# A change to a kernel

A Trainium2 kernel in raw Bass. Each change is traced through the code before it is run; then its result is given, and at the end why.

## The inputs

From the reference program:

~~~python
D_MODEL = 1024
BATCH = 1
SEQ = 512
DEPTH = 1
CHUNK = 64
EPS = 1e-6
POOL_WINDOWS = (2, 4, 8, 16)
POOL_WIDTH = D_MODEL
POOL_GROUP = POOL_WIDTH // len(POOL_WINDOWS)
LRU_WIDTH = D_MODEL
LRU_BLOCKS = 16
LRU_BLOCK = LRU_WIDTH // LRU_BLOCKS
CONV_WIDTH = 4
LRU_C = 8.0
SB_HEADS = 8
SB_HEAD_DIM = 128
SB_WIDTH = SB_HEADS * SB_HEAD_DIM
Q_BLOCK = 128
N_BRANCH = 3
IN_COLS = POOL_WIDTH + LRU_WIDTH + 3 * SB_WIDTH + N_BRANCH * D_MODEL
D_FF = ((8 * D_MODEL + 3 * 256 - 1) // (3 * 256)) * 256
DEPTH_2 = 2
HEAD_DIM = 64
MOBA_HEADS = 8
MOBA_BLOCK = 256
MOBA_TOPK = 3
MOBA_QCHUNK = 16
DIFF_HEADS = 4
DIFF_HEAD_DIM = 64
DIL_HEADS = 8
DIL_CONFIGS = ((128, 1), (512, 4), (2048, 16))
DIL_BLOCK = 128
MLA_HEADS = 4
MLA_Q_RANK = 256
MLA_KV_RANK = 128
MLA_NOPE_DIM = 128
MLA_ROPE_DIM = 64
MLA_V_DIM = 128
ROPE_THETA = 10000.0
REL_BUCKETS = 32
REL_MAX_DIST = 1024
N_BIAS_HEADS = MOBA_HEADS + DIFF_HEADS + DIL_HEADS
D_FF_2 = 2816
CONV_WIDTH_2 = 3
NEG = -1e30
def setup_inputs(seed=0):
    out = dict(first_inputs(seed))
    for name, value in second_inputs(seed + 1).items():
        if name != "x":
            out[name + "_2"] = value
    return out
def setup_inputs(seed=0):
    import zlib
    import numpy as np
    out = dict(_drawn_inputs(seed))
    spreads = {}
    factors = {'norm_mix': 3.035,
     'b_gate': 8.0,
     'b_rg': 8.0,
     'b_ig': 8.0,
     'q_norm': 8.0,
     'k_norm': 8.0,
     'norm_ffn': 3.776,
     'even_norm1_2': 4.173,
     'diff_subln_2': 5.131,
     'odd_norm1_2': 8.0,
     'mla_q_norm_2': 8.0,
     'mla_kv_norm_2': 8.0,
     'ffn_norm_2': 3.43,
     'ffn_conv_b_2': 4.972}
    for name, (base, spread) in spreads.items():
        noise = np.random.default_rng([zlib.crc32(name.encode()), seed]).standard_normal(out[name].shape)
        drawn = base * np.exp(spread * noise) if base else spread * noise
        out[name] = __import__('jax').numpy.asarray(drawn.astype(out[name].dtype))
    for name, factor in factors.items():
        out[name] = (out[name] * factor).astype(out[name].dtype)
    return out
~~~

## The kernel

This version passes the check below. Parts that the changes do not touch are left out, as marked.

~~~python
from contextlib import ExitStack
import math
import numpy as np
import concourse.bass as bass
from concourse import mybir
F32 = mybir.dt.float32
F32R = mybir.dt.float32r
ALU = mybir.AluOpType
ACT = mybir.ActivationFunctionType
AX = mybir.AxisListType
P = 128
S = 512
D = 1024
KT = D // P
NB = S // P
# ... lines 16 to 19 left out
CHUNK = KT * 2 * P
DOWN = HALF * P
NEG = -1e30
# ... lines 23 to 38 left out
STAGES = [("qk", 8, 0), ("v", 4, 0), ("mix", len(MIX), 0), ("out", 4, 0), ("ffn0", FT, 0), ("down0", 16, 1),
          ("eqk", 4, 0), ("ev", 4, 0), ("mq", 4, 0), ("eout", 4, 0), ("ffn1", FT, 0), ("down1", 16, 1),
          ("oqk", 6, 0), ("ov", 2, 0), ("mla", 2, 0), ("oout", 4, 0), ("ffn2", FT, 0), ("down2", 16, 1)]
BASE, WHERE, COUNT = {}, {}, {name: count for name, count, _ in STAGES}
_n, _in = 0, [0, 0]
for _name, _count, _kind in STAGES:
    BASE[_name], WHERE[_name] = _n, _in[_kind]
    _n, _in[_kind] = _n + _count, _in[_kind] + _count
CHUNKS = _n
MAIN, DOWNS = _in
UNITS = [(kind, n, u) for kind, pairs in (("diff", 4), ("moba", 4), ("dil", 4), ("mla", 2)) for n in range(pairs)
# ... lines 50 to 62 stand in the diff
                  ("b_ig", 8), ("lru_lambda", 8), ("qk_norm", 16), ("norm_ffn", 8), ("even_norm", 8),
                  ("odd_norm", 8), ("mla_q_norm", 2), ("mla_kv_norm", 1), ("ffn_norm", 16), ("final", 8),
                  ("ffn_b", 2 * FT), ("ffn_w", 6 * FT), ("subln", 8), ("one_scale", 16), ("even_scale", 16),
                  ("odd_scale", 12), ("subln_factor", 8), ("edge", 64), ("eps", 1)]:
# ... lines 67 to 69 left out
def program(nc, wmain, wdown, xin, cols_in, mats_in, rg_in, rope_in, onehot_in, add_in, rel_in, lam_in, out, table):
# ... lines 71 to 78 left out
    raw = place("raw", [P, 2, CHUNK])
    wh = place("w_high", [P, 2, CHUNK], F32R)
    wl = place("w_low", [P, 2, CHUNK], F32R)
    xT = place("x_residual", [P, KT, S])
    mla_qk_at = top[0]
    xh = place("x_high", [P, KT, S], F32R)
    xl = place("x_low", [P, KT, S], F32R)
    cols = place("columns", [P, NCOL])
    mats = place("matrices", [P, 8, P])
    ones, ident, negtri, negones, negmask, mask01, small_rot, pick = (mats[:, j, :] for j in range(8))
    rstd = place("rstd", [P, S])
    tmpa = place("temp_a", [P, 2, S])
    tmpb = place("temp_b", [P, 2, S])
    gs = place("gate_scaled", [P, 2, S])
# ... lines 93 to 99 left out
    qk = over("qk", [P, 16, S], 0)
# ... lines 101 to 126 left out
    yt = over("y_tokens", [P, NB, D], 24)
    tq = over("probs", [P, NB, S], 32)
    pts = over("probs_t", [P, 2, S], 36)
    qs = over("q_stage", [P, 2, S], 38)
    bt = over("bias", [P, 2, S], 40)
    rope = over("rope", [P, 2, S], 42)
    mla_qk = place("mla_qk", [P, KT, S], at=mla_qk_at)
# ... lines 134 to 152 left out
    dss = small[:, 24:40].rearrange("p (q h) -> p q h", q=NB)
# ... lines 154 to 162 left out
    with ExitStack() as ctx:
        names = {}
        def sem(name):
            if name not in names:
                names[name] = ctx.enter_context(nc.semaphore(name))
            return names[name]
        bank = [ctx.enter_context(nc.psum_tensor(f"bank{b}", [P, S], F32)) for b in range(8)]
        raw_landed = [sem("raw_landed_0"), sem("raw_landed_1")]
        high_ready, low_ready = sem("high_ready"), sem("low_ready")
# ... lines 172 to 176 left out
        class Steps:
            def __init__(self, eng, semaphore):
                self.eng, self.semaphore, self.n, self.here = eng, semaphore, 0, 0
            def __call__(self, instruction):
# ... lines 181 to 183 left out
                self.eng.wait_ge(self.semaphore, self.n)
        def repeat(eng, rounds, steps=None, per=0):
# ... lines 186 to 196 left out
        def col(name, k, n=1):
            if type(k) is int:
                return cols[:, COLS[name] + k:COLS[name] + k + n]
            return cols[:, bass.ds(k + COLS[name], n)]
        def tile(t, k, n=1):
# ... lines 202 to 207 stand in the diff
        @block.sync
        def _(sp_):
            def stream(name, count, down):
                source, width = (wdown, DOWN) if down else (wmain, CHUNK)
                n0, at = BASE[name], WHERE[name]
                def load(i, c):
# ... lines 214 to 216 left out
                    sp_.dma_start(raw[:, c, 0:width], src).then_inc(raw_landed[c], 16)
# ... lines 218 to 223 left out
            first, second = slice(0, CHUNK // 2), slice(CHUNK // 2, CHUNK)
            def load_x(n):
                sp_.dma_start(xT[:, 2 * n:2 * n + 2, :], xin[:, 2 * n:2 * n + 2, :]).then_inc(x_landed[n], 16)
            sp_.dma_start(raw[:, 0, first], wmain[0, :, first]).then_inc(begin_landed[0], 16)
# ... lines 228 to 230 left out
            sp_.dma_start(raw[:, 0, second], wmain[0, :, second]).then_inc(raw_landed[0], 16)
            load_x(2)
            load_x(3)
            sp_.dma_start(raw[:, 1, first], wmain[1, :, first]).then_inc(begin_landed[1], 16)
            sp_.dma_start(raw[:, 1, second], wmain[1, :, second]).then_inc(raw_landed[1], 16)
# ... lines 236 to 248 left out
        def _(pe):
            def products(target, stationary, moving, start=True, stop=True, arrive=None):
                n = len(stationary)
                for k, ((sh, sl), (mh, ml)) in enumerate(zip(stationary, moving)):
                    if arrive and k % arrive[2] == 0:
                        piece(arrive[0], arrive[1], k // arrive[2])
                    pe.matmul(target, sh, ml, start=start and k == 0, stop=False)
                    pe.matmul(target, sh, mh, start=False, stop=False)
                    last = pe.matmul(target, sl, mh, start=False, stop=stop and k == n - 1)
                return last
            def weights(c, j, kts=KT, width=2 * P, at=0):
                w = [slice(at + k * width + j * P, at + k * width + (j + 1) * P) for k in range(kts)]
                return [(wh[:, c, s], wl[:, c, s]) for s in w]
            def acts(h, l, first=0, kts=KT):
                return [(h[:, first + k, :], l[:, first + k, :]) for k in range(kts)]
# ... lines 264 to 269 left out
            def norm_sum(v):
                pe.wait_ge(sem("squares_ready"), v + 1)
                pe.matmul(bank[7][:, :], ones, tmpb[:, 0, :], start=True, stop=True).then_inc(sem("sums_ready"), 1)
# ... lines 273 to 278 left out
            def both_columns(c, x, read, target, ready, x_ready, at, n):
                for j in range(2):
                    pe.wait_ge(sem(read), at + j + 1)
                for k in range(KT):
# ... lines 283 to 285 left out
                    for j in range(2):
                        last = products(bank[target + j][:, :], weights(c, j)[k:k + 1], x[k:k + 1],
                                        start=k == 0, stop=k == KT - 1)
                        if k == KT - 1:
                            last.then_inc(sem(ready), 1)
            def feature_major(name, chunks, x, ready, read, free_after, x_ready, norm=None, first=0):
# ... lines 292 to 295 left out
                def tiles(i, n, c, j):
                    pe.wait_ge(sem(read), i * 4 + (2 * n + j + 1))
                    products(bank[first + 2 * c + j][:, :], weights(c, j), x,
                             arrive=None if j else (i * 2, n0 + n, 2)).then_inc(sem(ready), 1)
                both_columns(0, x, read, first, ready, x_ready, 0, n0)
                if norm:
                    norm_sum(norm)
                tiles(0, 1, 1, 0)
                tiles(0, 1, 1, 1)
                for i in repeat(pe, chunks // 2 - 1):
# ... lines 306 to 312 stand in the diff
                n0 = BASE[name]
                for i in repeat(pe, chunks // 2):
                    for c in range(2):
                        w = [(wh[:, c, k * S:(k + 1) * S], wl[:, c, k * S:(k + 1) * S]) for k in range(KT // 2)]
                        for b in range(NB):
                            if c == 0:
                                pe.wait_ge(sem(read), i * 4 + (b + 1))
                            tokens = slice(b * P, (b + 1) * P)
                            last = products(bank[b][:, :],
                                            [(h[:, tokens], l[:, tokens]) for h, l in x[4 * c:4 * c + 4]], w,
# ... lines 323 to 328 stand in the diff
                    pe.wait_ge(sem(s), v)
                if free:
                    pe.wait_ge(sem(free[0]), free[1])
                credit(read0, 2)
                credit(read1, 2)
                n0 = BASE[name]
                def part(i, n, c, x, read, x_ready=None):
                    if x_ready:
                        both_columns(c, x, read, 2 * c, ready, x_ready, at, n0 + 2 * n + c)
                        return
                    for j in range(2):
                        pe.wait_ge(sem(read), i * 2 + (at + 2 * n + j + 1))
                        products(bank[2 * c + j][:, :], weights(c, j), x,
                                 arrive=None if j else (i * 2, n0 + 2 * n + c, 2)).then_inc(sem(ready), 1)
                part(0, 0, 0, x0, read0, x0_ready)
                if norm:
                    norm_sum(norm)
                    pe.wait_ge(sem(free[0]), free[1] + 2)
# ... lines 347 to 350 left out
            def down(name, x, ready, read, free_after, x_ready, n):
# ... lines 352 to 355 left out
                def column(i, j):
                    pe.wait_ge(sem(read), i * 2 + (n * (KT + 2) + j + 1))
                    for c in range(2):
                        pe.wait_ge(sem(x_ready), n * FT + (c + 1) * HALF)
                        products(bank[j][:, :], weights(c, 0, HALF, P), x[c * HALF:(c + 1) * HALF],
                                 start=c == 0, stop=c == 1, arrive=(i * 4, n0 + 2 * j + c, 3))\
                            .then_inc(sem(ready), 1)
# ... lines 363 to 368 left out
            def last_column(chunk0, x, ready, read):
                def half(h, c, ks, **kw):
# ... lines 371 to 389 left out
                pe.wait_ge(sem(read), 2 * (KT + 2) + KT)
                half(0, 0, every, stop=False, arrive=(0, chunk0, 3))
                half(0, 1, every, start=False, arrive=(0, chunk0 + 1, 3)).then_inc(sem(ready), 1)
                half(1, 0, every, stop=False)
                sums(0)
                half(1, 1, slice(0, 4), start=False, stop=False)
                spread(0)
                half(1, 1, slice(4, HALF), start=False).then_inc(sem(ready), 1)
                sums(1)
                spread(1)
            def scores(g, b):
                kind, m, u = UNITS[g]
                n = (b + 1) * P
                q = slice(b * P, n)
                if b == 0:
# ... lines 405 to 421 stand in the diff
                if 2 * g + b // 2:
                    pe.wait_ge(sem("pt_odd" if b % 2 else "pt_even"), 2 * g + b // 2)
                for k in range(b + 1):
                    last = pe.transpose(bank[4 + b % 2][:, k * P:(k + 1) * P], tq[:, b, k * P:(k + 1) * P], ident)
                last.then_inc(sem("t_ready"), 1)
            def values(g, b):
                kind, m, u = UNITS[g]
                pe.wait_ge(sem("pt_odd" if b % 2 else "pt_even"), 2 * g + b // 2 + 1)
                if b == 0 and g:
                    pe.wait_ge(sem("y_read"), g)
# ... lines 432 to 437 left out
            def attend(first, end):
                for b in range(NB):
                    scores(first, b)
                fill(first, 0)
                for g in range(first, end):
                    for b in range(NB):
                        transposes(g, b)
                        if g + 1 < end:
                            scores(g + 1, b)
                        if (g, b) != (first, 0):
                            fill(g, b)
                        if b:
# ... lines 450 to 464 stand in the diff
                                stop=k == KT - 1)
                if k == KT - 1:
                    last.then_inc(sem("spare_ready"), 1)
            def out_product(name, half, t, k, target):
                n = 2 * half + t // 4
                if t % 4 == 0:
# ... lines 471 to 479 stand in the diff
                pe.matmul(spare(("rot", n)), small_rot, qk[:, 11 + n, :], start=True, stop=True)\
                  .then_inc(sem("spare_ready"), 1)
            def mla_query(j, k):
# ... lines 483 to 489 stand in the diff
            def mla_key(j):
                if j == 0:
                    chunk(0, BASE["mla"] + 1)
                products(spare(("uk", j)), weights(1, j, 1), [(ch[2], cl[2])]).then_inc(sem("spare_ready"), 1)
            def mla_value(b):
                tokens = slice(b * P, (b + 1) * P)
                products(spare(("uv", b)), [(ch[2][:, tokens], cl[2][:, tokens])],
                         [(wh[:, 1, 4 * P:8 * P], wl[:, 1, 4 * P:8 * P])]).then_inc(sem("spare_ready"), 1)
            def fill(g, b):
# ... lines 499 to 503 left out
                elif g == 9:
                    target = spare(("eturn", b))
                    pe.wait_ge(sem("y_token"), b + 1)
                    turn(target, 4 + b).then_inc(sem("spare_ready"), 1)
# ... lines 508 to 521 left out
                elif g == MLA:
                    target = spare(("oturn", b))
                    if b == 0:
                        pe.wait_ge(sem("y_read"), MLA)
                    turn(target, b).then_inc(sem("spare_ready"), 1)
                else:
                    t = 2 * (g - MLA - 1) + b // 2
                    first_half("oout", t, b % 2 * 2)
# ... lines 530 to 557 stand in the diff
                pe.wait_ge(sem("square_low"), t + 1)
                if t == 0:
                    pe.wait_ge(sem("exact_ready"), 2)
                for n, part in enumerate((sqh, sql)):
                    last = pe.matmul(bank[4][0:16, :], pick_r[:, 15 - t:31 - t], part[:, t % 4, :],
                                     start=t == 0 and n == 0, stop=t == 15 and n == 1)
                last.then_inc(sem("qk_sum"), 1)
            mixed = acts(xh, xl)
# ... lines 566 to 772 left out
            def ffn(n, v):
                paired(f"ffn{n}", FT, acts(xh, xl), acts(xh, xl), "f_ready", "f_scaled", "f_prod", [],
                       x0_ready=("xl_ready", KT * v), norm=v, at=n * (FT + 2),
                       free=(("out_read", "eo_read", "oo_read")[n], 10))
# ... lines 777 to 783 left out
            token_major("ev", 4, acts(xh, xl), "ev_ready", "ev_read", [("eqk_read", 12), ("token_copied", 2)])
            pe.wait_ge(sem("ev_read"), 12)
            attend(0, DIL)
            project_out("eout", "eo_ready", "eo_read", DIL, 0)
            ffn(1, 3)
            feature_major("oqk", 6, acts(xh, xl), "oqk_ready", "oqk_read", [], ("xl_ready", KT * 4), norm=4,
# ... lines 790 to 800 stand in the diff
            project_out("oout", "oo_ready", "oo_read", len(UNITS), 4)
            ffn(2, 5)
        @block.gpsimd
        def _(pool):
            def low(i, n, c, width=S):
                pool.wait_ge(high_ready, i + (n + 1))
                for p in range(PIECES):
                    part = slice(p * width, min((p + 1) * width, CHUNK if width == S else DOWN))
                    pool.tensor_tensor(wl[:, c, part], raw[:, c, part], wh[:, c, part].bitcast(F32),
                                       ALU.subtract).then_inc(low_ready, 1)
# ... lines 811 to 821 left out
                            low(i * 2, n0 + 2 * down + c, c)
            def query(g):
                kind, n, u = UNITS[g]
                half = slice(64 * u, 64 * u + 64)
# ... lines 826 to 834 stand in the diff
                    pool.wait_ge(sem("rope_staged"), 2 * n + u + 1)
                    pool.tensor_copy(qs[:, u, :], mla_qk[:, 2 * n + u, :]).then_inc(sem("q_staged"), 1)
                else:
                    first = {"moba": 0, "diff": 8, "dil": 0}[kind] + n
                    pool.tensor_copy(qs[half, u:u + 1, :], qk[half, first:first + 1, :]).then_inc(sem("q_staged"), 1)
                pool.wait_ge(sem("q_staged"), g + 1)
                if g >= 2:
                    pool.wait_ge(sem("s_read"), 4 * (g - 1))
                row = {"moba": 2 * n + u, "diff": 8 + n, "dil": 12 + 2 * n + u, "mla": MASK_ROW}[kind]
# ... lines 844 to 846 left out
                pool.dma_start(bt[:, u, :], src).then_inc(sem(f"bias_landed_{u}"), 16)
            def begin(g, lows, ready, ready_at, free, zeroed):
                pool.wait_ge(low_ready, PIECES * lows)
                pool.wait_ge(sem("d_read"), free)
                pool.wait_ge(sem(ready), ready_at)
                for u in range(2):
                    pool.memset(qs[64 - 64 * u:P - 64 * u, u, :], 0.0).then_inc(sem("qs_zero"), 1)
                    pool.wait_ge(sem("qs_zero"), zeroed + u + 1)
                if g == DIL:
                    for u in range(2):
                        pool.memset(gs[64 - 64 * u:P - 64 * u, u, :], 0.0).then_inc(sem("qs_zero"), 1)
# ... lines 858 to 860 left out
            for c in range(2):
                for p in range(PIECES):
                    part = slice(p * S, (p + 1) * S)
                    pool.wait_ge(sem("begin_high") if p < 2 else high_ready, c + 1)
# ... lines 865 to 904 left out
        def _(act):
            step = Steps(act, sem("act_step"))
            def refill(c, n, i=0, width=CHUNK):
                if type(i) is not int:
                    act.wait_ge(raw_landed[c], i * 8 + 16 * (n // 2 + 1))
                else:
                    act.wait_ge(raw_landed[c], 16 * ((i + n) // 2 + 1))
                act.activation(wh[:, c, 0:width], raw[:, c, 0:width], ACT.Copy).then_inc(high_ready, 1)
# ... lines 913 to 944 left out
            def ffn(n, v, gain, g0):
# ... lines 946 to 948 left out
                for i in repeat(act, FT // 2):
# ... lines 950 to 964 left out
                    for j in range(2):
                        act.wait_ge(sem("f_prod"), i * 2 + (n * (FT + 2) + j + 3))
                        act.activation(tile(ah, i * 2 + j), tmpb[:, j, :], ACT.Copy).then_inc(sem("f_high"), 1)
# ... lines 968 to 974 left out
            def last_deviations():
                act.preload_act_table(ACT.Sqrt)
                act.wait_ge(sem("square_added"), KT * 6 - 2)
                for h, tokens in enumerate(token_halves):
# ... lines 979 to 982 left out
                    act.activation(last_std[:, 2 * h:2 * h + 2], bank[3][:, 2 * h:2 * h + 2], ACT.Sqrt,
                                   bias=col("eps", 0), scale=1.0 / D).then_inc(sem("std_ready"), 1)
            def exponent(g, b):
                u, n = UNITS[g][2], (b + 1) * P
                act.wait_ge(sem("s_read"), 4 * g + b + 1)
                act.activation(tq[:, b, 0:n], tq[:, b, 0:n], ACT.Exp, bias=nm[:, u, b:b + 1], scale=-1.0,
                               accum_out=rs[:, u, b:b + 1]).then_inc(sem("p_ready"), 1)
            def copy_even(g, b):
                act.wait_ge(sem("t_ready"), 4 * g + b + 1)
                if 4 * g + b >= 2:
# ... lines 993 to 1001 stand in the diff
                    exponent(first, b)
                for g in range(first, end):
                    for b in range(NB):
                        if b % 2 == 0:
# ... lines 1006 to 1043 stand in the diff
                        mla_copy(("uq", 3 + at // 2), qk[:, 11 + at // 2, :], scale=192 ** -0.5)
                    elif at in (8, 10, 12, 14):
                        mla_copy(("uq", at // 2 - 4), mla_qk[:, at // 2 - 4, :], scale=192 ** -0.5)
                    elif 15 <= at < 19:
                        mla_copy(("uk", at - 15), mla_qk[:, at - 11, :])
                    elif 19 <= at < 23:
                        mla_copy(("uv", at - 19), vt[:, at - 19, S:2 * S])
            def project_out(name, ready, read, v, gain, g0, turned):
# ... lines 1052 to 1060 stand in the diff
                act.wait_ge(sem(ready), KT)
                refill(1, BASE[name] + 5)
            def begin(c):
                act.wait_ge(begin_landed[c], 16)
                act.activation(wh[:, c, 0:CHUNK // 2], raw[:, c, 0:CHUNK // 2], ACT.Copy).then_inc(sem("begin_high"), 1)
            def finish(c):
                act.wait_ge(raw_landed[c], 16)
                act.activation(wh[:, c, CHUNK // 2:CHUNK], raw[:, c, CHUNK // 2:CHUNK], ACT.Copy)\
                    .then_inc(high_ready, 1)
# ... lines 1070 to 1074 left out
            def squares(*tiles):
                for t in tiles:
                    act.activation(qk[:, 8 + t, :], xT[:, t, :], ACT.Square).then_inc(sem("x_square"), 1)
# ... lines 1078 to 1093 left out
            act.activation(exact[:, :, :], mats[:, 1:5, :], ACT.Copy).then_inc(sem("exact_ready"), 1)
# ... lines 1095 to 1121 left out
                    act.wait_ge(sem("token_copied"), 1)
# ... lines 1123 to 1256 left out
            act.wait_ge(sem("oqk_read"), 16)
            for t in range(3):
                if t == 2:
                    act.wait_ge(sem("c_sum"), 1)
                act.activation(tmpb[:, t % 2, :], qk[:, 8 + t, :], ACT.Square).then_inc(sem("c_square"), 1)
# ... lines 1262 to 1273 left out
        def _(dve):
            step = Steps(dve, sem("dve_step"))
# ... lines 1276 to 1318 left out
                dve.tensor_copy(token_rstd, bank[source][:, 0:NB]).then_inc(sem("token_copied"), 1)
                dve.wait_ge(sem("token_copied"), n)
# ... lines 1321 to 1358 left out
            def ffn(n, v, gain, g0):
                inverse(v)
                for i in repeat(dve, FT // 2, step, 2 if n else 0):
# ... lines 1362 to 1365 left out
                    if n:
                        for j in range(2):
# ... lines 1368 to 1373 left out
                            dve.scalar_tensor_tensor(a[:, 2:S], gs[:, j, 0:S - 2], col("ffn_w", i * 2 + (k + j)),
                                                     a[:, 2:S], ALU.mult, ALU.add).then_inc(sem("f_conv"), 1)
# ... lines 1376 to 1380 left out
                    for j in range(2):
                        dve.wait_ge(sem("f_high"), i * 2 + (n * FT + j + 1))
                        dve.tensor_tensor(tile(al, i * 2 + j), tmpb[:, j, :], tile(ah, i * 2 + j).bitcast(F32),
                                          ALU.subtract).then_inc(sem("f_low"), 1)
                    dve.wait_ge(sem("f_low"), i * 2 + (n * FT + 2))
                residual("d_ready", "d_read", v + 1, gain, g0, n)
            def shifted(g, b):
                u, n = UNITS[g][2], (b + 1) * P
                dve.wait_ge(sem(f"bias_landed_{u}"), 16 * (g // 2 + 1))
                dve.wait_ge(sem("s_ready"), 4 * g + b + 1)
# ... lines 1391 to 1397 stand in the diff
                dve.wait_ge(sem("t_ready"), 4 * g + b + 1)
                if 4 * g + b >= 2:
                    dve.wait_ge(sem("pv_done"), 4 * g + b - 1)
                dve.tensor_copy(pts[:, 1, 0:(b + 1) * P], bank[5][:, 0:(b + 1) * P]).then_inc(sem("pt_odd"), 1)
            def blocks(t, n=P):
                return t.rearrange("p (b n) -> p b n", b=NB)
            def normalised(g):
# ... lines 1405 to 1407 left out
                if kind != "diff":
                    dh, c = (P, (4 + 2 * n + u) * P) if kind == "mla" else (64, n * P + 64 * u)
                    dve.tensor_tensor(yt[:, :, c:c + dh], blocks(bank[6][:, 0:NB * dh]),
                                      rd[:, u, :].unsqueeze(2).to_broadcast([P, NB, dh]), ALU.mult)\
                       .then_inc(sem("y_read"), 1)
                    return
                if u:
                    step(dve.tensor_scalar(rd[:, 1, :], rd[:, 1, :], nlam, None, ALU.mult))
                dve.tensor_tensor(blocks((tmpa, tmpb)[u][:, 0, :]), blocks(bank[6][:, :]),
                                  rd[:, u, :].unsqueeze(2).to_broadcast([P, NB, P]), ALU.mult)\
                   .then_inc(sem("y_read"), 1)
                if u:
                    dve.wait_ge(sem("y_read"), g + 1)
                    y, w = yt[:, :, (4 + n) * P:(5 + n) * P], blocks(tmpa[:, 1, :])
# ... lines 1422 to 1434 stand in the diff
                for g in range(first, end):
                    for b in range(NB):
                        if b % 2:
# ... lines 1438 to 1474 stand in the diff
                elif g == 8:
# ... lines 1476 to 1482 stand in the diff
                elif DIL <= g < MLA:
                    at = 4 * (g - DIL) + b
# ... lines 1485 to 1500 stand in the diff
                dve.wait_ge(sem("xh_ready"), t + 1)
                dve.scalar_tensor_tensor(xl[:, t, :], xT[:, t, :], col("norm_mix", t), xh[:, t, :].bitcast(F32),
                                         ALU.mult, ALU.subtract).then_inc(sem("xl_ready"), 1)
            for t in range(1, KT):
                dve.wait_ge(sem("x_square"), t + 1)
                step(dve.tensor_tensor(tmpb[:, 0, :], tmpb[:, 0, :] if t > 1 else qk[:, 8, :], qk[:, 8 + t, :], ALU.add))
            dve.sem_inc(sem("squares_ready"), 1)
            inverse(0)
            def lambdas():
                dve.wait_ge(inputs_landed, 4 * 16)
                for k in range(2):
                    step(dve.tensor_tensor(tmpa[:, 0, 0:64], lamb[:, 2 * k, :], lamb[:, 2 * k + 1, :], ALU.mult))
                    dve.tensor_reduce(lam2[:, k:k + 1], tmpa[:, 0, 0:64], AX.X, ALU.add).then_inc(sem("lambda_sums"), 1)
# ... lines 1514 to 1720 left out
            dve.wait_ge(sem("c_sum"), 3)
# ... lines 1722 to 1764 left out
def _constants():
    p = np.arange(P)
    upper = (p[None, :] > p[:, None]).astype(np.float32)
    rot = np.zeros((P, P), np.float32)
# ... lines 1769 to 1772 left out
    mats = np.stack([np.ones((P, P)), np.eye(P), -(p[:, None] >= p[None, :]).astype(np.float32),
                     -np.ones((P, P)), np.where(upper > 0, 0.0, NEG), upper, rot, np.tile(p == 15, (P, 1))], axis=1).astype(np.float32)
    freq = (np.float32(10000.0) ** (-np.arange(32, dtype=np.float32) / np.float32(32))).astype(np.float32)
    angle = (np.arange(S, dtype=np.float32)[None, :] * freq[:, None]).astype(np.float32)
    rope = np.stack([np.tile(np.cos(angle), (4, 1)), np.tile(np.sin(angle), (4, 1))], axis=1).astype(np.float32)
# ... lines 1778 to 1782 left out
    add = np.stack([causal] * 12 + [dilated] * 8 + [causal]).astype(np.float32)
# ... lines 1784 to 1787 left out
def _layout(x, norm_mix, w_in, b_gate, w_pool, pool_scale, conv_w, conv_b, w_rg, b_rg, w_ig, b_ig, lru_lambda,
# ... lines 1789 to 1796 left out
    uq = mla_w_uq_2[0].reshape(2 * P, 4, 192)
    uq = np.concatenate([uq[:, :, :P].reshape(2 * P, -1), uq[:, :, P:].reshape(2 * P, -1)], axis=1)
# ... lines 1799 to 1816 left out
    mats, rope, onehot, add, edge = _constants()
# ... lines 1818 to 1854 left out
~~~

## The check

Each version is built for the chip and then run in the instruction-level simulator with its race detector on. The run must end, and the outputs must be finite and agree with the reference within bounds. A version can fail by a data race, a semaphore race, a deadlock, NaN or inf, wrong values, a read of memory that it has not written, or a refusal by the build. The simulator fills memory that was never written with NaN and refuses most reads of bytes that still belong to an earlier tile. The race detector takes semaphore waits and drains, with what follows from them, as order. Queue order serves between TensorE's matmuls and transposes, except in the row-tile case below; on another engine it does not order a compute instruction's write after an earlier compute instruction's read, whatever the distance. It also counts as data races, when nothing orders them, two engines on one PSUM bank and 32-partition quadrant, reads included; two matmuls from different row tiles of one tiling mode into one bank and quadrant; and two Pool instructions in which different Q7 cores both read or both write the same 16 partitions, the cores being counted from each operand's start partition. A wait on an engine's compute instruction covers its earlier compute instructions. Most reads of SBUF or PSUM bytes last written under another tensor's name are refused, padding included.

## Change 1, to the kernel above

~~~diff
--- before.py
+++ after.py
@@ -50,13 +50,15 @@
          for u in range(2)]
 MOBA, DIL, MLA = 8, 16, 24
 SPARE = {}
-for _use in ([("mq", t) for t in range(8)] + [("eturn", t) for t in range(4)] + [("eout", t) for t in range(8)]
+for _use in ([("mq", t) for t in range(8)] + [("eturn", t) for t in range(4)] + [("eout", t) for t in range(6)]
              + [("rot", 0), ("uq", 4), ("uq", 5), ("rot", 1), ("rot", 2)] + [("uq", j) for j in range(4)]
              + [("uk", j) for j in range(4)] + [("uv", b) for b in range(4)]
-             + [("oturn", t) for t in range(4)] + [("oout", t) for t in range(8)]):
+             + [("oturn", t) for t in range(4)] + [("oout", t) for t in range(6)]):
     SPARE[_use] = len(SPARE)
-TURN_BANK = (4, 5, 7, 6)
-OUT_BANK = (2, 3, 0, 1, 4, 5, 6, 7)
+SPARE_BANK = {use: (7, 2)[n % 2] for use, n in SPARE.items()}
+SCORES = ((0, 0), (1, 0), (0, P), (3, 0))
+TURN_BANK = (3, 0, 1, 6)
+OUT_BANK = (7, 2, 3, 0, 1, 6, 4, 5)
 COLS = {}
 _at = 0
 for _name, _k in [("norm_mix", 8), ("b_gate", 24), ("pool_scale", 8), ("conv_w", 32), ("conv_b", 8), ("b_rg", 8),
@@ -202,6 +204,13 @@
             if type(k) is int:
                 return t[:, k, :]
             return t[:, bass.ds(k, 1), :].rearrange("p a s -> p (a s)")
+        def spare_bank(use):
+            return bank[SPARE_BANK[use]][:, :]
+        def spare_read(use):
+            return sem(f"spare_read_{SPARE[use] % 2}")
+        def spare_free(eng, *uses):
+            for use in uses:
+                eng.wait_ge(spare_read(use), SPARE[use] // 2 + 1)
         def cut(k, n):
             return slice(k, k + n) if type(k) is int else bass.ds(k, n)
         block = ctx.enter_context(nc.Block())
@@ -306,7 +315,7 @@
                     for c in range(2):
                         for j in range(2):
                             tiles(i, 2 + c, c, j)
-            def token_major(name, chunks, x, ready, read, free_after):
+            def token_major(name, chunks, x, ready, read, free_after, behind_first=None):
                 for s, v in free_after:
                     pe.wait_ge(sem(s), v)
                 credit(read, 4)
@@ -323,6 +332,8 @@
                                             start=c == 0, stop=c == 1, arrive=None if b else (i * 2, n0 + c, 1))
                             if c == 1 or b == NB - 1:
                                 last.then_inc(sem(ready), 1)
+                            if behind_first and c == 0 and b == 0:
+                                behind_first()
             def paired(name, chunks, x0, x1, ready, read0, read1, free_after, x0_ready=None, x1_ready=None,
                        norm=None, at=0, free=None):
                 for s, v in free_after:
@@ -405,17 +416,19 @@
                     pe.wait_ge(sem("q_staged"), g + 1)
                     if kind == "mla":
                         pe.wait_ge(sem("rope_staged"), g - MLA + 1)
-                if g:
-                    pe.wait_ge(sem("s_read"), 4 * (g - 1) + b + 1)
+                read = (4 * g - 1, 4 * g - 2, 4 * g + 1, 4 * g)[b]
+                if read > 0:
+                    pe.wait_ge(sem("s_read"), read)
+                target = bank[SCORES[b][0]][:, SCORES[b][1]:SCORES[b][1] + n]
                 if kind == "mla":
                     if g == MLA and b == 0:
-                        pe.wait_ge(sem("spare_read"), SPARE["uv", 3] + 1)
+                        spare_free(pe, ("uv", 2), ("uv", 3))
                         pe.wait_ge(sem("roped"), 3)
-                    pe.matmul(bank[b][:, 0:n], qs[:, u, q], mla_qk[:, 4 + 2 * m + u, 0:n], start=True, stop=False)
-                    last = pe.matmul(bank[b][:, 0:n], gs[:, u, q], qk[:, 11, 0:n], start=False, stop=True)
+                    pe.matmul(target, qs[:, u, q], mla_qk[:, 4 + 2 * m + u, 0:n], start=True, stop=False)
+                    last = pe.matmul(target, gs[:, u, q], qk[:, 11, 0:n], start=False, stop=True)
                 else:
                     k = {"moba": 4, "diff": 12, "dil": 4}[kind] + m
-                    last = pe.matmul(bank[b][:, 0:n], qs[:, u, q], qk[:, k, 0:n], start=True, stop=True)
+                    last = pe.matmul(target, qs[:, u, q], qk[:, k, 0:n], start=True, stop=True)
                 last.then_inc(sem("s_ready"), 1)
             def transposes(g, b):
                 pe.wait_ge(sem("p_ready"), 4 * g + b + 1)
@@ -450,15 +463,15 @@
                             values(g, b - 1)
                     values(g, NB - 1)
             def spare(use):
-                if SPARE[use]:
-                    pe.wait_ge(sem("spare_read"), SPARE[use])
-                return bank[7][:, :]
+                if SPARE[use] > 1:
+                    pe.wait_ge(spare_read(use), SPARE[use] // 2)
+                return spare_bank(use)
             def turn(target, t):
                 for b in range(NB):
                     last = pe.transpose(target[:, b * P:(b + 1) * P], yt[:, b, t * P:(t + 1) * P], ident)
                 return last
             def moba_product(t, k):
-                target = spare(("mq", t)) if k == 0 else bank[7][:, :]
+                target = spare(("mq", t)) if k == 0 else spare_bank(("mq", t))
                 if t % 2 == 0 and k % 2 == 0:
                     piece(0, BASE["mq"] + t // 2, k // 2)
                 last = products(target, weights(t // 2 % 2, t % 2)[k:k + 1], acts(xh, xl)[k:k + 1], start=k == 0,
@@ -471,9 +484,11 @@
                     piece(0, BASE[name] + n, k)
                 w = slice(k * S + t % 4 * P, k * S + (t % 4 + 1) * P)
                 h, l = YS[name, half]
-                return products(target, [(wh[:, n % 2, w], wl[:, n % 2, w])], [(h[k], l[k])], start=k == 0, stop=k == 3)
+                whole = t >= 6
+                return products(target, [(wh[:, n % 2, w], wl[:, n % 2, w])], [(h[k], l[k])],
+                                start=k == 0 and not (whole and half), stop=k == 3 and not (whole and not half))
             def first_half(name, t, k):
-                last = out_product(name, 0, t, k, spare((name, t)) if k == 0 else bank[7][:, :])
+                last = out_product(name, 0, t, k, spare((name, t)) if k == 0 else spare_bank((name, t)))
                 if k == 3:
                     last.then_inc(sem("spare_ready"), 1)
             def rotate(n):
@@ -483,7 +498,7 @@
                 if j == 4 and k == 0:
                     pe.wait_ge(sem("cl_ready"), 3)
                     chunk(0, BASE["mla"])
-                last = products(spare(("uq", j)) if k == 0 else bank[7][:, :], weights(0, j, 2, 6 * P)[k:k + 1],
+                last = products(spare(("uq", j)) if k == 0 else spare_bank(("uq", j)), weights(0, j, 2, 6 * P)[k:k + 1],
                                 [(ch[k], cl[k])], start=k == 0, stop=k == 1)
                 if k:
                     last.then_inc(sem("spare_ready"), 1)
@@ -530,28 +545,21 @@
                     first_half("oout", t, b % 2 * 2 + 1)
             def project_out(name, ready, read, units, turned):
                 first, heads = YT[name, 1], 2 if name == "eout" else 1
-                free = (("pt_even", 2 * units), ("pt_odd", 2 * units), ("spare_read", SPARE[name, 5] + 1), ("y_read", units))
+                pe.wait_ge(sem("s_read"), 4 * units)
                 for h in range(4):
                     if h == 3:
                         for t in (6, 7):
-                            pe.wait_ge(sem("s_read"), 4 * units)
+                            pe.wait_ge(sem("pt_odd" if t % 2 else "pt_even"), 2 * units)
                             for k in range(4):
-                                last = out_product(name, 0, t, k, bank[t - 6][:, :])
-                            last.then_inc(sem("spare_ready"), 1)
+                                out_product(name, 0, t, k, bank[OUT_BANK[t]][:, :])
                     pe.wait_ge(sem("y_read"), units - heads * (3 - h))
-                    pe.wait_ge(sem(free[h][0]), free[h][1])
                     turn(bank[TURN_BANK[h]], first + h).then_inc(sem("turned"), 1)
                 credit(read, 4)
-                for k in range(4):
-                    pe.wait_ge(sem("turn_read"), turned + k + 1)
-                    for t in range(4):
-                        if k == 0 and t >= 2:
-                            pe.wait_ge(sem("spare_read"), SPARE[name, 4 + t] + 1)
-                        last = out_product(name, 1, t, k, bank[OUT_BANK[t]][:, :])
-                        if k == 3:
-                            last.then_inc(sem(ready), 1)
-                for t in range(4, KT):
+                spare_free(pe, (name, 4), (name, 5))
+                for t in range(KT):
                     for k in range(4):
+                        if t == 0:
+                            pe.wait_ge(sem("turn_read"), turned + k + 1)
                         last = out_product(name, 1, t, k, bank[OUT_BANK[t]][:, :])
                     last.then_inc(sem(ready), 1)
             def qk_sum(t):
@@ -790,11 +798,13 @@
                           first=2)
             pe.wait_ge(sem("d_read"), 20)
             token_scales(4)
-            for t in range(3):
-                pe.wait_ge(sem("c_square"), t + 1)
-                pe.matmul(bank[6 + t // 2][:, :], ones, tile(tmpb, t % 2), start=t != 1,
-                          stop=t != 0).then_inc(sem("c_sum"), 1)
-            token_major("ov", 2, acts(xh, xl), "ov_ready", "ov_read", [("oqk_read", 16), ("token_copied", 3)])
+            def compressed_sums():
+                for t in range(3):
+                    pe.wait_ge(sem("c_square"), t + 1)
+                    pe.matmul(bank[6 + t // 2][:, :], ones, tmpb[:, t % 2, :], start=t != 1,
+                              stop=t != 0).then_inc(sem("c_sum"), 1)
+            token_major("ov", 2, acts(xh, xl), "ov_ready", "ov_read", [("oqk_read", 16), ("token_copied", 3)],
+                        compressed_sums)
             pe.wait_ge(sem("ov_read"), 8)
             pe.wait_ge(sem("c_var"), 2)
             attend(DIL, len(UNITS))
@@ -826,9 +836,9 @@
                 if g >= 2:
                     pool.wait_ge(sem("s_ready"), 4 * (g - 1))
                 if g == MOBA or kind == "moba" and u == 0:
-                    pool.wait_ge(sem("spare_read"), SPARE["mq", 2 * n] + 1)
+                    spare_free(pool, ("mq", 2 * n))
                 if g == MLA:
-                    pool.wait_ge(sem("spare_read"), SPARE["uq", 3] + 1)
+                    spare_free(pool, ("uq", 2), ("uq", 3))
                     pool.wait_ge(sem("roped"), 3)
                 if kind == "mla":
                     pool.tensor_copy(gs[half, u, :], qk[half, n + 12, :]).then_inc(sem("rope_staged"), 1)
@@ -993,9 +1003,14 @@
                     act.wait_ge(sem("pv_done"), 4 * g + b - 1)
                 act.activation(pts[:, 0, 0:(b + 1) * P], bank[4][:, 0:(b + 1) * P], ACT.Copy)\
                    .then_inc(sem("pt_even"), 1)
-            def spare_refill(use, c, n):
-                act.wait_ge(sem("spare_ready"), SPARE[use] + 1)
-                refill(c, n)
+            def spare_refill(use, c, n, second):
+                part = slice(CHUNK // 2, CHUNK) if second else slice(0, CHUNK // 2)
+                if not second:
+                    act.wait_ge(sem("spare_ready"), SPARE[use] + 1)
+                    act.wait_ge(raw_landed[c], 16 * (n // 2 + 1))
+                half = act.activation(wh[:, c, part], raw[:, c, part], ACT.Copy)
+                if second:
+                    half.then_inc(high_ready, 1)
             def attend(first, end):
                 act.preload_act_table(ACT.Exp)
                 for b in range(NB):
@@ -1006,38 +1021,38 @@
                             copy_even(g, b)
                         if g + 1 < end:
                             exponent(g + 1, b)
-                        spare_read(g, b)
-                        if b == 1:
-                            refilled(g)
+                        spare_out(g, b)
+                        if b % 2:
+                            refilled(g, b == 3)
                     if g == MOBA - 1:
                         act.wait_ge(sem("diff_var"), 1)
                         act.activation(dss, dss, ACT.Sqrt).then_inc(sem("diff_std"), 1)
                         act.preload_act_table(ACT.Exp)
-            def refilled(g):
+            def refilled(g, second):
                 if g in (2, 4, 6):
-                    spare_refill(("mq", g - 1), g // 2 % 2 ^ 1, BASE["mq"] + 1 + g // 2)
+                    spare_refill(("mq", g - 1), g // 2 % 2 ^ 1, BASE["mq"] + 1 + g // 2, second)
                 elif g == 9:
-                    spare_refill(("mq", 7), 1, BASE["mq"] + 5)
+                    spare_refill(("mq", 7), 1, BASE["mq"] + 5, second)
                 elif g == 14:
-                    spare_refill(("eout", 3), 0, BASE["eout"] + 2)
+                    spare_refill(("eout", 3), 0, BASE["eout"] + 2, second)
                 elif g == 20:
-                    spare_refill(("uq", 3), 0, BASE["mla"] + 2)
+                    spare_refill(("uq", 3), 0, BASE["mla"] + 2, second)
                 elif g == 22:
-                    spare_refill(("uv", 3), 1, BASE["mla"] + 3)
+                    spare_refill(("uv", 3), 1, BASE["mla"] + 3, second)
                 elif g == 27:
-                    spare_refill(("oout", 3), 0, BASE["oout"] + 2)
+                    spare_refill(("oout", 3), 0, BASE["oout"] + 2, second)
             def turn_high(name, half, t, source):
                 act.activation(YS[name, half][0][t], source, ACT.Copy,
                                scale=col("subln" if name == "eout" else "one_scale", YT[name, half] + t))\
                    .then_inc(sem("turn_high"), 1)
             def mla_copy(use, target, **kw):
                 act.wait_ge(sem("spare_ready"), SPARE[use] + 1)
-                act.activation(target, bank[7][:, :], ACT.Copy, **kw).then_inc(sem("spare_read"), 1)
-            def spare_read(g, b):
+                act.activation(target, spare_bank(use), ACT.Copy, **kw).then_inc(spare_read(use), 1)
+            def spare_out(g, b):
                 if g in (9, MLA):
                     name, use = ("eout", "eturn") if g == 9 else ("oout", "oturn")
                     act.wait_ge(sem("spare_ready"), SPARE[use, b] + 1)
-                    turn_high(name, 0, b, bank[7][:, :])
+                    turn_high(name, 0, b, spare_bank((use, b)))
                 elif DIL <= g < MLA:
                     at = 4 * (g - DIL) + b
                     if at in (2, 4):
@@ -1052,9 +1067,9 @@
                 for h in range(4):
                     act.wait_ge(sem("turned"), turned + h + 1)
                     turn_high(name, 1, h, bank[TURN_BANK[h]][:, :])
-                spare_refill((name, 7), 1, BASE[name] + 3)
+                refill(1, BASE[name] + 3)
                 for t in range(KT):
-                    if t == 4:
+                    if t == 3:
                         act.wait_ge(sem(ready), 4)
                         refill(0, BASE[name] + 4)
                     split_x(v, t, gain, g0, (read, 4))
@@ -1391,7 +1406,8 @@
                 if g:
                     dve.wait_ge(sem("t_ready"), 4 * (g - 1) + b + 1)
                 dve.sem_inc(sem("shift_begun"), 1)
-                dve.tensor_tensor_reduce(tq[:, b, 0:n], bank[b][:, 0:n], bt[:, u, 0:n][:, ::-1], -1.0,
+                scores = bank[SCORES[b][0]][:, SCORES[b][1]:SCORES[b][1] + n]
+                dve.tensor_tensor_reduce(tq[:, b, 0:n], scores, bt[:, u, 0:n][:, ::-1], -1.0,
                                          3.0e38, ALU.add, ALU.min, nm[:, u, b:b + 1])\
                    .then_inc(sem("s_read"), 1)
             def copy_odd(g, b):
@@ -1422,13 +1438,13 @@
                     step(dve.tensor_tensor(y, blocks(tmpa[:, 0, :]), blocks(tmpb[:, 0, :]), ALU.add))
                     step(dve.tensor_tensor(w, y, y, ALU.mult))
                     step(dve.tensor_reduce(dss[:, :, n:n + 1], w, AX.X, ALU.add))
-            def diff_normed():
-                dve.wait_ge(sem("diff_std"), 1)
-                step(dve.reciprocal(dss, dss))
-                for h in range(4):
-                    y = yt[:, :, (4 + h) * P:(5 + h) * P]
-                    dve.tensor_tensor(y, y, dss[:, :, h:h + 1].to_broadcast([P, NB, P]), ALU.mult)\
-                       .then_inc(sem("y_token"), 1)
+            def diff_normed(h):
+                if h == 0:
+                    dve.wait_ge(sem("diff_std"), 1)
+                    step(dve.reciprocal(dss, dss))
+                y = yt[:, :, (4 + h) * P:(5 + h) * P]
+                dve.tensor_tensor(y, y, dss[:, :, h:h + 1].to_broadcast([P, NB, P]), ALU.mult)\
+                   .then_inc(sem("y_token"), 1)
             def attend(first, end):
                 for b in range(NB):
                     shifted(first, b)
@@ -1438,37 +1454,38 @@
                             copy_odd(g, b)
                         if g + 1 < end:
                             shifted(g + 1, b)
-                        if g == MOBA and b == 3:
-                            diff_normed()
-                        spare_read(g, b)
+                        if MOBA + 1 <= 4 * (g - MOBA) + b + MOBA <= MOBA + 4:
+                            diff_normed(4 * (g - MOBA) + b - 1)
+                        spare_out(g, b)
                     normalised(g)
                     if g == MOBA - 1:
                         dve.tensor_scalar(dss, dss, 1.0 / P, EPS, ALU.mult, ALU.add).then_inc(sem("diff_var"), 1)
             def moba_copy(t):
                 target = t // 2 + 4 * (t % 2)
                 dve.wait_ge(sem("spare_ready"), SPARE["mq", t] + 1)
-                dve.scalar_tensor_tensor(qk[:, target, :], bank[7][:, :], col("even_scale", target), rstd[:, :],
-                                         ALU.mult, ALU.mult).then_inc(sem("spare_read"), 1)
+                dve.scalar_tensor_tensor(qk[:, target, :], spare_bank(("mq", t)), col("even_scale", target), rstd[:, :],
+                                         ALU.mult, ALU.mult).then_inc(spare_read(("mq", t)), 1)
             def turn_low(name, half, t, source, high, read):
                 dve.wait_ge(sem("turn_high"), high)
                 h, l = YS[name, half]
                 dve.scalar_tensor_tensor(l[t], source, col("subln" if name == "eout" else "one_scale", YT[name, half] + t),
-                                         h[t].bitcast(F32), ALU.mult, ALU.subtract).then_inc(sem(read), 1)
+                                         h[t].bitcast(F32), ALU.mult, ALU.subtract).then_inc(read, 1)
             def half_added(name, t):
                 dve.wait_ge(sem("spare_ready"), SPARE[name, t] + 1)
-                dve.tensor_tensor(xT[:, t, :], xT[:, t, :], bank[7 if t < 6 else t - 6][:, :], ALU.add)\
-                   .then_inc(sem("spare_read"), 1)
+                dve.tensor_tensor(xT[:, t, :], xT[:, t, :], spare_bank((name, t)), ALU.add)\
+                   .then_inc(spare_read((name, t)), 1)
             def rotated(n):
                 x, use = qk[:, 11 + n, :], SPARE["rot", n]
                 if n == 0:
                     dve.wait_ge(sem("rope_landed"), 16)
                 dve.wait_ge(sem("spare_ready"), use + 1)
-                dve.tensor_tensor(tmpb[:, 0, :], bank[7][:, :], rope[:, 1, :], ALU.mult).then_inc(sem("spare_read"), 1)
-                dve.wait_ge(sem("spare_read"), use + 1)
+                dve.tensor_tensor(tmpb[:, 0, :], spare_bank(("rot", n)), rope[:, 1, :], ALU.mult)\
+                   .then_inc(spare_read(("rot", n)), 1)
+                spare_free(dve, ("rot", n))
                 step(dve.tensor_tensor(x, x, rope[:, 0, :], ALU.mult))
                 dve.tensor_tensor(x, x, tmpb[:, 0, :], ALU.add).then_inc(sem("roped"), 1)
                 dve.wait_ge(sem("roped"), n + 1)
-            def spare_read(g, b):
+            def spare_out(g, b):
                 if g < 7:
                     if b == 3:
                         moba_copy(g)
@@ -1476,7 +1493,7 @@
                     if b == 3:
                         moba_copy(7)
                 elif g == 9:
-                    turn_low("eout", 0, b, bank[7][:, :], b + 1, "spare_read")
+                    turn_low("eout", 0, b, spare_bank(("eturn", b)), b + 1, spare_read(("eturn", b)))
                 elif 10 <= g < DIL:
                     if b == 3:
                         half_added("eout", g - 10)
@@ -1485,16 +1502,13 @@
                     if at in (0, 5, 6):
                         rotated((0, 5, 6).index(at))
                 elif g == MLA:
-                    turn_low("oout", 0, b, bank[7][:, :], 8 + b + 1, "spare_read")
+                    turn_low("oout", 0, b, spare_bank(("oturn", b)), 8 + b + 1, spare_read(("oturn", b)))
                 elif g > MLA and b % 2:
                     half_added("oout", 2 * (g - MLA - 1) + b // 2)
             def project_out(name, ready, read, v, gain, g0, high):
                 for h in range(4):
-                    if h == 3:
-                        half_added(name, 6)
-                        half_added(name, 7)
-                    turn_low(name, 1, h, bank[TURN_BANK[h]][:, :], high + h + 1, "turn_read")
-                dve.wait_ge(sem("spare_read"), SPARE[name, 7] + 1)
+                    turn_low(name, 1, h, bank[TURN_BANK[h]][:, :], high + h + 1, sem("turn_read"))
+                spare_free(dve, (name, 4), (name, 5))
                 residual(ready, read, v, gain, g0, banks=OUT_BANK)
             dve.wait_ge(cols_landed, 16)
             for t in range(KT):
~~~

### Trace

1. The hunks, in order.
- Tables: eout/oout spare uses shrink to 6 each. SPARE_BANK alternates 7, 2. SCORES is new; TURN_BANK and OUT_BANK have new values.
- Helpers: `spare_bank`, `spare_read` (two semaphores by parity), `spare_free`.
- `token_major`: `behind_first` hook.
- PE `scores`: targets in banks 0, 1, 0+P, 3, with new `s_read` waits.
- PE `spare`, `moba_product`, `out_product`, `first_half`, `mla_query`: two banks; t=6,7 accumulate whole.
- PE `project_out`: new waits, banks and order.
- oqk/ov: sums on banks 6, 7 move behind the first ov product.
- Pool `query`: parity waits.
- ACT: half refills at b=1 and b=3; `spare_out`; refill waits.
- DVE: score slices, `diff_normed(h)`, parity increments, no `half_added` for 6 and 7.

2. SPARE numbers: mq 0-7, eturn 8-11, eout 12-17, rot0 18, uq4 19, uq5 20, rot1 21, rot2 22, uq0-3 23-26, uk 27-30, uv 31-34, oturn 35-38, oout 39-44. `spare(use)` waits `spare_read(use) >= n//2`. For n=2 that is sem 0 at 1 (use 0 read); for n=21, sem 1 at 10 (use 19 read); for n=44, sem 0 at 22 (use 42 read). Each is the last reader of the same bank. Uses 0 and 1 have no wait: bank 2 last served ev, and `ev_read` 12 = credit 4 + 8 covers it. `spare_ready` still counts one per use, since t=6,7 no longer increment it.

3. Can ACT and DVE increments on one parity semaphore change places? Use n is read only after `spare_ready` n+1, and its production waited for use n-2's increment. Even chain 18 (DVE), 20 (ACT), 22 (DVE), 24 (ACT) is therefore ordered. No wait can be met by a different increment.

4. Did data consumers rely on the old one-step chain? rot1 reads qk 12, written by the uq4 copy (19): its spare wait is sem 1 at 10, exactly use 19. rot2 reads qk 13 from uq5 (20): sem 0 at 11, exactly use 20. MLA units read uk/uv results: `spare_free` of 33 and 34 covers both chains. Pool at MLA waits 25 and 26, covering uq0-3. Pool moba n waits mq 2n on sem 0 at n+1. The moba key tile comes from mq 2n+1: mq1 is covered by mq3's spare wait, and mq7 by eturn 1's wait (sem 1 at 4) at g=9, before unit 14. All close.

5. Scores. The slice for b=2 is columns 128:512 of bank 0, width 384; it fits. Waits are (4g-1, 4g-2, 4g+1, 4g). For g=0: none, none, 1, none. For g=5: 19 = (4,2) read, 18 = (4,1), 21 = (5,0), 20 = (4,3). For g=27: 107, 106, 109, 108. Every earlier reader of the bank is ordered, so DVE reading b=0 never meets PE writing b=2. The `start=True` for b=2 clears bits over the whole bank, as the Trainium skill's PSUM page says of the zero region, but b=0 has no sum open by then; data is untouched.

6. Does the 4g+1 wait cycle? In unit g, PE issues transposes(g,0) and scores(g+1,0) before scores(g+1,2). DVE's shifted(g+1,0) needs `t_ready` 4g+1, `s_ready` 4g+5 and the bias. The bias for g+1 needs `s_read` 4g, and the work DVE has ahead needs values(g-1,3) and fill(g-1,3), already issued. For `first`, `shifted(first,0)` follows scores(first,0). No cycle.

7. Half refills. At b=1 ACT waits the spare use and raw, and writes columns 0:1024; at b=3 it writes 1024:2048 and increments `high_ready`. The wait on the second instruction covers the first, and no other `high_ready` increment falls between. Could Pool's `low` block ACT's b=3? ACT there needs shifted(g+1,3), on the same bias g+1 that the old b=1 point already needed; it needs nothing of g+2. The refill at g=2 is for mq4, that at g=27 for project_out: both late enough.

8. `project_out`. `s_read` 4*units frees banks 0, 1, 3. Turns go to 3, 0, 1, then 6 after `y_read` = units. t=6,7 go to banks 4, 5 after `pt_even` and `pt_odd` 2*units (two increments each per unit). Half 0 has start at k=0, stop never; half 1 has start never, stop at k=3. No other matmul enters banks 4, 5 meanwhile, so the bits survive and the sum is whole. `spare_free` of 4 and 5 covers banks 7 and 2: eout 16, 17 and oout 43, 44. Banks 3, 0, 1, 6 are written from t=2 on, after `turn_read` +4 at t=0.

9. Does removing `spare_refill((name,7),...)` expose slot 1? ACT's `refill(1, ...)` follows `turned + 4`; that turn is issued on PE after t=6,7, so it covers their reads of wh/wl. `refill(0)` at t=3 waits `ready` 4, meaning t=0..3, all chunk 2. PE needs no `split_x` output for that. Closed.

10. The next ffn waits read count 10, residual t=0..5: banks 7, 2, 3, 0, 1, 6. Its first part uses 0, 1 and norm_sum uses 7; banks 2, 3 come after 12. DVE's residual adds t=6,7 once, with both halves; `half_added` covers exactly 0..5 (g=10..15; g=25..27 with odd b).

11. `diff_normed`: the condition gives (8,1), (8,2), (8,3), (9,0) for h=0..3. `diff_std` comes from ACT after unit 7, which needs only `diff_var`, set by DVE at the end of 7. eturn b waits `y_token` b+1, so the fourth is ready for fill(9,3). The reciprocal is fenced by `step`.

12. Compressed sums. ov uses banks 0-3, sums use 6 and 7, and `token_copied` 3 is now waited before them. ACT's third square needs `c_sum` 1, and PE's first ov product now precedes it, needing ov chunk 0 in wh/wl. Could ACT refill ov chunk 0 only after its squares? Those refill lines are left out. The printed pattern, `refill(1, BASE[name] + 5)` at a stage's end, prefetches the next stage's chunks, and ov has one round, so the hook runs once. `start=t != 1` keeps one sum in bank 6. tmpb 0 is rewritten only after `c_sum` 1. No fault appears in print.

13. Weighing. No bank, count or accumulation fault emerged. The riskiest new access is scores b=2 into bank 0 beside the DVE read of b=0, closed by `s_read` 4g+1. The remaining uncertainty is the unseen placement of the ov refill. The forecast is a pass.

Verdict before the run: it passes the check (chance of passing: 85 in 100).

### Result

The version failed with a data race.

~~~text
RaceCondition: Single-core race (core 0)
READ(qk_r_98) without proper synchronization with prior op WRITE(qk_r_98) which is Activation instruction #809, but this READ is only synchronized with Activation instructions through #807.
Prior Instruction I-10465 : ACT Activation wait:S[spare_ready]>=39 out=[dt.float32r@qk_r_98_set+1536:[[8192, 128], [1, 512]]] in=[dt.float32@bank7_set:[[512, 128], [1, 512]], 0, dt.float32@columns_55_set+358:[[472, 128], [1, 1]], 0] func=ActivationFunctionType.Copy  update:S[turn_high]++1
Current Instruction I-7149 :  PE Matmult out=[dt.float32@bank2_set:[[512, 128], [1, 512]]] in=[dt.float32r@qk_r_98_set+1536:[[8192, 128], [1, 512]], dt.float32r@w_high_50_set+1536:[[4096, 128], [1, 128]]] start_tensor_calc=False stop_tensor_calc=False tile_size=(128, 128) tile_position=(0, 0) 
~~~

## Trying a fix

PE is the reader: `first_half("oout", 0, 3)`, fill (25,1), multiplies tile 3 of the turned activations into bank 2, spare use 39. The prior write is ACT's `turn_high` for ("oturn", 3), use 38, hence `spare_ready`>=39 and bank 7. The old single count made `spare` for use 39 wait until use 38 had been read. The new line `pe.wait_ge(spare_read(use), SPARE[use] // 2)` waits for `spare_read_1` at 19, which is use 37; nothing before the k=3 read orders use 38. Step 4 did not list these consumers. The repair must order `turn_high` and `turn_low` of the fourth turn before k=3, so it belongs in `first_half`. Eout 0 likewise waits only for use 10; there scores(11,2)'s `s_read` wait at 45 likely covers eturn 3, but the same line states it.

~~~diff
--- before.py
+++ after.py
@@ -489,4 +489,6 @@
                                 start=k == 0 and not (whole and half), stop=k == 3 and not (whole and not half))
             def first_half(name, t, k):
+                if t == 0 and k == 3:
+                    spare_free(pe, (name[0] + "turn", 3))
                 last = out_product(name, 0, t, k, spare((name, t)) if k == 0 else spare_bank((name, t)))
                 if k == 3:
~~~

Use 38 is awaited as `spare_read_0` at 20, use 11 as `spare_read_1` at 6. DVE's `turn_low` increments these after `turn_high`, so both halves of tile 3 are ordered. The fourth turn is issued in fill (24,3) or (9,3), before this wait, and its readers need no later PE work, so no cycle arises. The next increment of each count needs PE past the wait. The main remaining risk is a second fault in the odd `project_out`. Chance of passing: 88 in 100.

The patched version passed the check.

The run confirms that the wait removes the reported race, and the check found no second fault in the odd `project_out`; the patched version was not run on a chip. The wait cures the fault: PE now waits for the data it multiplies at k=3, and the two-bank scheme stays whole. The `eout` half was not tested alone. It rests on left-out fill lines and may only repeat existing order.

## Why change 1 failed

A wait that frees a buffer orders the uses it counts and what came before them; the result of a later use, even the one just before the reader, needs another wait or an order that already stands. Before the change, `oturn` 3 was use 40 and `oout` 0 use 41, so one wait at 41 did both jobs. The rule comes from the check. The Trainium skill's architecture page calls unsynchronised cross-engine access to the same memory a real hazard, so a chip could read stale tiles (not run).

The trace in hindsight. Step 4 asked the right question, "Did data consumers rely on the old one-step chain?", but listed only the `rot`, `uq`, `uk`, `uv` and `mq` consumers and then wrote "All close." It never visited `return products(target, [(wh[:, n % 2, w], wl[:, n % 2, w])], [(h[k], l[k])],` for t=0, which reads the results of the four turns.

Step 2 had verified only that "Each is the last reader of the same bank", which is true but answers bank reuse alone. Its numbers, `oturn` 35-38 and `oout` 39-44, were enough to show that the wait before `oout` 0 passes over the last turn. Step 13 weighed the scores in bank 0 as the riskiest access and forecast a pass, though this pair had never been checked. Step 4's results for `rot` hold, and the patched version needed no wait there.

To carry over. When one counting semaphore for a single buffer is split by parity into two, list every consumer of data produced by the immediately preceding use. The wait that frees the bank now reaches back two uses and by itself no longer covers it, so check that some other order does, and add a wait only where none does.
